# A change to a kernel

A Trainium2 kernel in Tile. Each change is traced through the code before it is run; then its result is given, and at the end why.

## The inputs

From the reference program:

~~~python
D_MODEL = 1024
BATCH = 1
SEQ = 128
DEPTH = 1
DEC_BATCH = 1
DEC_SEQ = 2048
PAST_LEN = 128
GRID_W = 64
MIX_WIDTH = D_MODEL
A_WIDTH = MIX_WIDTH // 2
B_WIDTH = MIX_WIDTH - A_WIDTH
HEAD_DIM = 64
A_HEADS = A_WIDTH // HEAD_DIM
DECAY_LORA = 64
ICLR_LORA = 64
IN_WIDTH = 4 * A_WIDTH + 4 * B_WIDTH
IN_SPLITS = tuple(int(s) for s in np.cumsum([A_WIDTH] * 4 + [B_WIDTH] * 3))
NORM_EPS = 1e-6
GN_EPS = 64e-5
kernel_name = "bidir_rwkv7_shortconv_hybrid_dit_step"
_drawn_inputs = setup_inputs
def setup_inputs(seed: int = 0) -> dict:
    key = jax.random.key(seed)
    ks = jax.random.split(key, 32)
    f32 = jnp.float32
    L = DEPTH
    def nrm(k, shape, s):
        return jax.random.normal(k, shape, f32) * s
    return {
        "x_prompt": nrm(ks[0], (BATCH, SEQ, D_MODEL), 1.0),
        "x_sample": nrm(ks[1], (DEC_BATCH, DEC_SEQ, D_MODEL), 1.0),
        "c": nrm(ks[2], (DEC_BATCH, D_MODEL), 1.0),
        "state_wkv": nrm(ks[3], (DEC_BATCH, DEPTH, 2, A_HEADS, HEAD_DIM, HEAD_DIM), 0.5),
        "c_ctx": nrm(ks[4], (D_MODEL,), 1.0),
        "w_ada": nrm(ks[5], (L, D_MODEL, 3 * D_MODEL), 0.5 * D_MODEL ** -0.5),
        "b_ada": nrm(ks[6], (L, 3 * D_MODEL), 0.02),
        "norm_g": 1.0 + nrm(ks[7], (L, D_MODEL), 0.02),
        "w_in": nrm(ks[8], (L, D_MODEL, IN_WIDTH), D_MODEL ** -0.5),
        "shift_mu": jax.random.uniform(ks[9], (L, 3, A_WIDTH), f32),
        "decay_w0": jax.random.uniform(ks[10], (L, 2, A_WIDTH), f32, -4.0, 1.0),
        "decay_down": nrm(ks[11], (L, 2, D_MODEL, DECAY_LORA), D_MODEL ** -0.5),
        "decay_up": nrm(ks[12], (L, 2, DECAY_LORA, A_WIDTH), 0.5 * DECAY_LORA ** -0.5),
        "iclr_bias": nrm(ks[13], (L, 2, A_WIDTH), 0.5),
        "iclr_down": nrm(ks[14], (L, 2, D_MODEL, ICLR_LORA), D_MODEL ** -0.5),
        "iclr_up": nrm(ks[15], (L, 2, ICLR_LORA, A_WIDTH), 0.5 * ICLR_LORA ** -0.5),
        "kk_scale": 0.85 + nrm(ks[16], (L, A_WIDTH), 0.05),
        "ka_scale": 1.0 + nrm(ks[17], (L, A_WIDTH), 0.05),
        "bonus_rk": nrm(ks[18], (L, A_WIDTH), 0.1),
        "gn_w": 1.0 + nrm(ks[19], (L, A_WIDTH), 0.02),
        "gn_b": nrm(ks[20], (L, A_WIDTH), 0.02),
        "conv_w": nrm(ks[21], (L, 3, B_WIDTH), 3.0 ** -0.5),
        "w_out": nrm(ks[22], (L, MIX_WIDTH, D_MODEL), MIX_WIDTH ** -0.5),
        "final_g": 1.0 + nrm(ks[23], (D_MODEL,), 0.02),
    }
def setup_inputs(seed=0):
    import zlib
    import numpy as np
    out = dict(_drawn_inputs(seed))
    spreads = {}
    factors = {'state_wkv': 8.0, 'gn_w': 8.0, 'gn_b': 8.0, 'final_g': 2.904}
    for name, (base, spread) in spreads.items():
        noise = np.random.default_rng([zlib.crc32(name.encode()), seed]).standard_normal(out[name].shape)
        drawn = base * np.exp(spread * noise) if base else spread * noise
        out[name] = __import__('jax').numpy.asarray(drawn.astype(out[name].dtype))
    for name, factor in factors.items():
        out[name] = (out[name] * factor).astype(out[name].dtype)
    return out
~~~

## The kernel

This version passes the check below. Parts that the changes do not touch are left out, as marked.

~~~python
import numpy as np
from contextlib import ExitStack
import concourse.bass as bass
from concourse import mybir
from concourse.masks import make_identity
F32 = mybir.dt.float32
F32R = mybir.dt.float32r
BF16 = mybir.dt.bfloat16
AF = mybir.ActivationFunctionType
ALU = mybir.AluOpType
PSUM = bass.MemoryType.PSUM
DRAM = bass.MemoryType.DRAM
NT = 2176
NCTX = 128
BLK = [(0, 384), (384, 384), (768, 384), (1152, 384), (1536, 384), (1920, 256)]
THIRD = [(0, 1), (2, 3), (4, 5)]
DEC = 0.6065306597126334
V_MU, V_W0, V_IB, V_KK, V_KA, V_RK, V_GW, V_GB, V_CW, V_NG, V_BSH, V_BSC, V_C, V_CC = (
    0, 12, 20, 28, 32, 36, 40, 44, 48, 60, 68, 76, 84, 92)
NV = 100
D_MU1, D_MUH, D_W0H, D_IBH, D_KA2, D_RKQ, D_GWH, D_GBH, D_CWH = 0, 12, 24, 32, 40, 44, 48, 52, 56
ND = 68
class Ctx:
    pass
def place(d, h):
    x = 1 - h if d == 0 else h
    return slice(x * 64, x * 64 + 64)
class Pool:
    def __init__(self, K, name, side, bufs=1, space=None):
        kw = dict(space=space) if space else {}
        self.cm = K.tc.tile_pool(name=name, bufs=bufs, side=side, reuse_waits="tile", **kw)
        self.tile = self.cm.__enter__().tile
    def close(self):
        self.cm.__exit__(None, None, None)
def phase1(K):
    nc, tc, A, S = K.nc, K.tc, K.A, K.S
    V, G, P, T = nc.vector, nc.gpsimd, nc.scalar, nc.tensor
# ... lines 38 to 46 left out
    idt = cp.tile([128, 128], F32, name="idt")
    make_identity(nc, idt)
    vec = cp.tile([128, NV], F32, name="vec")
    nc.sync.dma_start(vec[:], A["vec"])
    ones = tp.tile([128, 128], F32, tag="pv", name="ones", bufs=1)
    nc.sync.dma_start(ones[:], A["cst"][:, 0:128])
    onr = cp.tile([128, 128], F32R, name="onr")
    V.tensor_copy(onr[:], ones[:])
    onf = cp.tile([128, 128], F32R, name="onf")
    V.tensor_scalar(onf[:], ones[:], 0.0, 1.0, ALU.mult, ALU.add)
    smask = ca.tile([128, 384], BF16, name="smask")
    eps = cp.tile([128, 1], F32, name="eps")
    V.memset(eps[:], 1e-6)
    nln2 = cp.tile([128, 1], F32, name="nln2")
    V.memset(nln2[:], -0.6931471805599453)
    dv = cp.tile([128, ND], F32, name="dv")
    def ts(o, i, s1, s2=None, o0=ALU.mult, o1=ALU.add, eng=V):
        if s2 is None:
            eng.tensor_scalar(o, i, s1, None, o0)
        else:
            eng.tensor_scalar(o, i, s1, s2, o0, o1)
# ... lines 68 to 75 left out
    def vcol(i):
        return vec[:, i:i + 1]
    def dcol(i):
        return dv[:, i:i + 1]
    def load_up():
        raw = ta_.tile([128, 2, 2, 512], F32, tag="x", name="upraw", bufs=1)
        for h in range(2):
            nc.sync.dma_start(raw[h * 64:h * 64 + 64], A["wup"].rearrange("n (d p) c -> p n d c", d=2))
        parts = ca.tile([128, 8, 512], F32R, tag="upx", name="ups")
        hi, lo = [parts[:, i:i + 4].rearrange("p (n d) c -> p n d c", d=2) for i in (0, 4)]
        for n in range(2):
            V.tensor_copy(hi[:, n], raw[:, n])
            V.tensor_tensor(lo[:, n], raw[:, n], hi[:, n].bitcast(F32), ALU.subtract)
            for d in range(2):
                up[n, d] = (hi[:, n, d], lo[:, n, d])
    kept = set()
    late = []
    def load_w(cb):
        w = wp.tile([128, 2, 8, 128], F32R, tag="w", name=f"w{cb}_{K.u()}", bufs=4)
        if cb in kept:
            nc.sync.dma_start(w[:].bitcast(F32), S["wsp"][cb])
            return w
        raw = wp.tile([128, 8, 128], F32, tag="wr", name=f"wr{cb}_{K.u()}", bufs=2)
        nc.sync.dma_start(raw[:], A["win"][cb])
        P.copy(w[:, 0], raw[:])
        V.tensor_tensor(w[:, 1], raw[:], w[:, 0].bitcast(F32), ALU.subtract)
        nc.sync.dma_start(S["wsp"][cb], w[:].bitcast(F32))
        kept.add(cb)
        return w
    def run(gen):
        for _ in gen:
            pass
    def make_h(j, x):
        t0, n = BLK[j]
        xt, rt = x
        hh = (hr if j in (0, 3) else hl).tile([128, 2, 8, 384], F32R, tag="h", name=f"h{j}")
# ... lines 112 to 123 left out
    def dense(w, hh, n, nm):
        ps = pmm.tile([128, 384], F32, tag="mm", name=f"mm{nm}_{K.u()}")
        products(ps, w, hh, n, range(8))
        return ps
    def products(ps, w, hh, n, ks):
        for k in ks:
            T.matmul(ps[:, :n], w[:, 0, k], hh[:, 0, k, :n], start=k == 0, stop=False)
            T.matmul(ps[:, :n], w[:, 0, k], hh[:, 1, k, :n], start=False, stop=False)
            K.dense = T.matmul(ps[:, :n], w[:, 1, k], hh[:, 0, k, :n], start=False, stop=k == 7).ins
    sc = cp.tile([128, 8, 2], F32, name="silu_c")
    th = tp.tile([128, 8, 2], F32, tag="silth", name="silth")
# ... lines 135 to 139 left out
    def load_x(j, pool=ta_, tag="x"):
        t0, n = BLK[j]
        xt = pool.tile([128, 8, 384], F32, tag=tag, name=f"x{j}")
        nc.sync.dma_start(xt[:, :, :n], A["xt"].rearrange("(k p) t -> p k t", p=128)[:, :, t0:t0 + n])
        return xt
    scp = cp.tile([128, 8, 32], F32, name="scp")
    G.memset(scp[:], 0.0)
    V.tensor_copy(scp[:, :, 0:2], sc[:])
    sel = cp.tile([128, 2], F32, name="sel")
    nc.sync.dma_start(sel[:], A["cst"][:, 512:514])
    def mod_rows(ps, wt, ks):
        for i, k in enumerate(ks):
            q = 32 * (k % 4)
            T.matmul(ps[q:q + 32, :], scp[:, k, :], wt[:, i, :], start=k < 4, stop=k >= 4)
    def parts_of(t_, n, nm, eng):
        hi = ta_.tile([128, 384], F32R, tag="hsh", name=f"hsh{nm}", bufs=1)
        lo = ta_.tile([128, 384], F32R, tag="vt", name=f"hsl{nm}", bufs=1)
        P.copy(hi[:, :n], t_[:, :n])
        eng.tensor_tensor(lo[:, :n], t_[:, :n], hi[:, :n].bitcast(F32), ALU.subtract)
        return hi, lo
    def part_sum(o, t_, n, nm, eng=G):
        hi, lo = parts_of(t_, n, nm, eng)
        ps = pax.tile([128, 384], F32, tag="ax", name=f"ps{nm}")
        T.matmul(ps[:, :n], o[:], hi[:, :n], start=True, stop=False)
        T.matmul(ps[:, :n], o[:], lo[:, :n], start=False, stop=True)
        return ps
    def norm(*a):
        run(norm_steps(*a))
        return xb[a[0]]
    def norm_steps(j, xt, eng=G):
        t0, n = BLK[j]
        acc = ta_.tile([128, 384], F32, tag="kk" if j == 1 else "nrm", name=f"ssq{j}", bufs=1)
        P.activation(acc[:, :n], xt[:, 0, :n], AF.Square)
        for k in range(1, 8):
            sq = ta_.tile([128, 384], F32, tag="t", name=f"sqx{j}_{k}", bufs=2)
# ... lines 175 to 184 left out
    hsl = [hr.tile([128, 8, 512], F32, tag="h", name="wadas0")]
    hsl += [hl.tile([128, 12, 512], F32, tag="h", name=f"wadas{i}") for i in range(1, 3)]
# ... lines 187 to 190 left out
    def first_products(ws, ks):
        n = BLK[0][1]
        if ks[0] == 0:
            psf.extend(pmm.tile([128, 384], F32, tag="mm", name=f"mmf{i}_{K.u()}") for i in range(len(ws)))
        for ps, w in zip(psf[-len(ws):], ws):
            products(ps, w, hs[0], n, ks)
    psm = {}
    for i, b in enumerate((0, 2, 1, 3)):
        pr = pmm.tile([128, 512], F32, tag="mm", name=f"psrow{b}")
# ... lines 200 to 210 left out
        rows = tp.tile([128, 512], F32, tag="pv", name=f"modrow{b}", bufs=1)
        V.tensor_copy(rows[:], pr[:])
        hf = b % 2
        if hf not in psm:
            psm[hf] = pax.tile([128, 8, 2], F32, tag="ax", name=f"psmod{hf}")
        for cb in range(4):
            T.matmul(psm[hf][:, b // 2 * 4 + cb, :], rows[:, cb * 128:(cb + 1) * 128], sel[:], start=True, stop=True)
        if b >= 2:
            gs = cp.tile([128, 4, 2], F32, name=f"gs{hf}")
            sh = cp.tile([128, 4, 2], F32, name=f"sh{hf}")
# ... lines 221 to 227 left out
        if i == 1:
            h0 = make_h(0, xb[0])
            while next(h0) < 4:
                pass
            xb[1] = norm(1, x1, V)
            first_products(wlora, range(4))
    run(h0)
    first_products(ws0, range(4))
    first_products(wlora + ws0, range(4, 8))
    NRAW = 2
    rawl = [cp.tile([128, 6, 66], F32, name=f"rawl{i}") for i in range(NRAW)]
    rawc = [cp.tile([128, 130], F32, name=f"rawc{i}") for i in range(1)]
# ... lines 240 to 245 left out
    NPP = 1
    pp = [[ca.tile([128, 6, 65], F32, name=f"pp{d}_{i}") for i in range(NPP)] for d in range(2)]
# ... lines 248 to 250 left out
    carry = cp.tile([128, 2, 3, 64], F32, name="vcarry")
    cnt = dict(raw=0, rawc=0, pp=0)
    def rot(lst, key):
        i = cnt[key]
        cnt[key] = i + 1
        return lst[i % len(lst)]
    def lat_off(j):
        return 128 if j == 0 else 0
    def shifted(ps, j, mi, g, nm, bufs=2):
        t0, n = BLK[j]
        lo = lat_off(j)
        R = (n - lo) // 64
        rp = rot(rawl, "raw")
        P.copy(rp[:, :R, 1:65], ps[:, lo:n].rearrange("p (r c) -> p r c", c=64))
        q1 = tp.tile([128, 384], F32, tag="q1", name=f"q1{nm}_{K.u()}", bufs=2)
        P.activation(q1[:, :n], ps[:, :n], AF.Identity, scale=dcol(D_MU1 + mi * 4 + g))
        s = tp.tile([128, 384], F32, tag="sh", name=f"sh{nm}_{K.u()}", bufs=2)
# ... lines 268 to 272 left out
        o = ta_.tile([128, 384], F32, tag="or" if nm == "v" else f"o{nm}", name=f"o{nm}_{K.u()}", bufs=bufs)
        V.scalar_tensor_tensor(o[:, :n], s[:, :n], dcol(D_MUH + mi * 4 + g), q1[:, :n], ALU.mult, ALU.add)
        return o
    def spill(name, g, j, t_, nm):
        t0, n = BLK[j]
        nc.sync.dma_start(S[name][g * 128:(g + 1) * 128, t0:t0 + n], t_[:, :n])
# ... lines 279 to 281 left out
    def pair():
        npair[0] += 1
        nm = f"pair{npair[0]}"
        if late and npair[0] % 2:
            return wp.tile([128, 2, 384], F32, tag="wr", name=nm, bufs=2)
        return ta_.tile([128, 2, 384], F32, tag="sp", name=nm, bufs=2)
    def spill2(d, k, g, j, t_):
        t0, n = BLK[j]
        nc.sync.dma_start(S[f"ops{d}"][k:k + 2, g * 128:(g + 1) * 128, t0:t0 + n].rearrange("k p t -> p k t"), t_[:, :, :n])
    def staging(t_):
        npair[1] += 1
        if len(late) == 1:
            return wp.tile([128, 384], F32, tag="wr", name=f"stage{npair[1]}", bufs=2)
        if late:
            k = npair[1] % 8 * 384
            return spare[0][:, k:k + 384]
        return t_
    def triangles(g, j, todo):
        t0, n = BLK[j]
        nch, c0 = n // 64, t0 // 64
        ps = [pax.tile([128, 6, 64], F32, tag="ax", name=f"psA{g}_{j}_{x[0]}") for x in todo]
        for u in range(nch):
            us = slice(u * 64, u * 64 + 64)
            for h in range(2):
                r = slice(h * 64, h * 64 + 64)
                for p_, (d, al, be, _) in zip(ps, todo):
                    x, y = (be, al) if d == 0 else (al, be)
                    T.matmul(p_[place(d, h), u, :], x[r, us], y[r, us], start=True, stop=True)
        for p_, (d, _, _, t_) in zip(ps, todo):
            o = t_[:, :].rearrange("p (k u i) -> p k u i", k=2, i=32)
            P.copy(o[:, :, :nch], p_[:, :nch].rearrange("p u (k i) -> p k u i", k=2))
# ... lines 313 to 316 left out
    def mixA(g, j, ws, hh, lw, pre):
# ... lines 318 to 320 left out
        if j % 2 == 0:
            pcsum[g] = tp.tile([128, 2, 12], F32, tag="pcs", name=f"pcs{g}_{j}", bufs=2)
        pcs = pcsum[g]
        tl = lambda tag, b=1: (tp if tag == "sg" else ta_).tile([128, 384], F32, tag=tag, name=f"{tag}_{g}_{j}_{K.u()}", bufs=b)
# ... lines 325 to 337 left out
        rS = shifted(psr or dense(wr_, hh, n, "r"), j, 0, g, "r", 1)
        kds, todo = [], []
        for d in range(2):
            cs = slice(g * 128, g * 128 + 128)
            def lup(which):
                ps = pmm.tile([128, 384], F32, tag="mm", name=f"up{which}_{K.u()}")
                hi, lo = up[which, d]
                x = lw[which * 2 + d]
                T.matmul(ps[:, :n], hi[:, cs], x[:, :n], start=True, stop=False)
                T.matmul(ps[:, :n], lo[:, cs], x[:, :n], start=False, stop=True)
                return ps
# ... lines 349 to 379 left out
            spill2(d, 2 - 2 * d, g, j, kb)
            todo.append((d, al, be, staging(ta)))
            if not late or d:
                triangles(g, j, todo)
                todo = []
            kds.append(kd)
        if j % 2:
# ... lines 387 to 394 left out
    def gateA(g, j, ws, hh, bsum):
        t0, n = BLK[j]
        nch = n // 64
        tl = lambda tag, b=1: (tp if tag == "sg" else ta_).tile([128, 384], F32, tag=tag, name=f"{tag}_{g}_{j}_{K.u()}", bufs=b)
        wv, wg = ws
        vS = shifted(dense(wv, hh, n, "v"), j, 2, g, "v", 1)
        psv = pax.tile([128, 3, 128], F32, tag="ax", name=f"psv{g}_{j}")
        for i in range(n // 128):
            T.transpose(psv[:, i, :], vS[:, i * 128:(i + 1) * 128], idt[:])
        vt = (wp if late else ta_).tile([128, 3, 128], F32, tag="wr" if late else "vt", name=f"vt{g}_{j}", bufs=2 if late else 1)
# ... lines 405 to 409 left out
        mn = ta_.tile([128, 3, 2], F32, tag="vmean", name=f"vmean{g}_{j}", bufs=1)
# ... lines 411 to 424 left out
    def convB(g, j, ws, hh):
        t0, n = BLK[j]
        lo = lat_off(j)
        R = (n - lo) // 64
# ... lines 429 to 431 left out
        ct = tp.tile([128, 384], F32, tag="q1", name=f"ct{g}_{j}", bufs=2)
# ... lines 433 to 435 left out
        def taps(o, prev, mid, nxt):
            ts(o, mid, cw[1])
            if prev is not None:
                V.scalar_tensor_tensor(o, prev, cw[0], o, ALU.mult, ALU.add)
            if nxt is not None:
                V.scalar_tensor_tensor(o, nxt, cw[2], o, ALU.mult, ALU.add)
        o = tp.tile([128, 7, 64], F32, tag="ob", name=f"ob{g}_{j}", bufs=2)
# ... lines 443 to 453 left out
        pv = tp.tile([128, 8, 64], F32, tag="pv", name=f"pv{g}_{j}", bufs=1)
# ... lines 455 to 471 left out
    def gateB(g, j, ws, hh, conv):
# ... lines 473 to 475 left out
        R = (n - lo) // 64
# ... lines 477 to 479 left out
        sg = tp.tile([128, 384], F32, tag="sg", name=f"sgb{g}_{j}", bufs=2)
# ... lines 481 to 483 left out
        bsv = tp.tile([128, 7, 64], F32, tag="pv", name=f"bsv{g}_{j}", bufs=1)
# ... lines 485 to 499 left out
    def gate_rows():
        for b in range(2):
            pr = pmm.tile([128, 512], F32, tag="mm", name=f"psgr{b}")
            for k2 in range(4):
                wt = wp.tile([128, 2, 512], F32, tag="wr", name=f"wgate{b}{k2}", bufs=2)
# ... lines 505 to 507 left out
            rows = tp.tile([128, 512], F32, tag="pv", name=f"gaterow{b}", bufs=1)
# ... lines 509 to 511 left out
            pg = pmm.tile([2, 512], F32, tag="mm", name=f"psgate{b}")
            T.matmul(pg[:], sel[:], rows[:], start=True, stop=True)
            gr = tp.tile([2, 512], F32, tag="pv", name=f"gate{b}", bufs=1)
# ... lines 515 to 518 left out
    def lora_down(j, wd, wi, pre):
        n = BLK[j][1]
        nm = j % 2
        lw = [ta_.tile([128, 384], F32R, tag=f"lw{i}_{nm}", name=f"lw{i}_{j}") for i in range(4)]
        for which, (w, fn) in enumerate(((wd, AF.Tanh), (wi, AF.Copy))):
            ps = pre[which] if pre else dense(w, hs[j], n, f"l{which}")
            f = tp.tile([128, 384], F32, tag="q1", name=f"lf{which}_{j}", bufs=2)
# ... lines 526 to 532 left out
    def coming(j, j2):
        yield from norm_steps(j, load_x(j))
        yield from make_h(j, xb[j])
        yield from norm_steps(j2, load_x(j2))
    for t3, js in enumerate(THIRD):
        wd, wi = wlora if t3 == 0 else (load_w(32), load_w(33))
        lws, pre, conv, sums = {}, {}, {}, {}
        if t3:
            late.append(t3)
        more = coming(*THIRD[t3 + 1]) if t3 < 2 else iter(())
        WA, WB = ((4, 0), (8, 12)), ((20, 24), (28, 16))
        early = gate_rows() if t3 == 0 else iter(())
        def prepare(j):
            if j not in hs:
                if t3 == 0:
                    pre[0] = psf[2:]
                    mraw = ta_.tile([128, 384], F32, tag="t", name="smaskraw", bufs=2)
                    nc.sync.dma_start(mraw[:], A["cst"][:, 128:512])
                    V.tensor_copy(smask[:], mraw[:])
                run(make_h(j, xb[j]))
            lws[j] = lora_down(j, wd, wi, psf[:2] if j == 0 else None)
        def turn(h, ga, gb):
            nonlocal more
            wa = [load_w(cb + ga) for cb in WA[h]] if t3 or ga or h else ws0
            first = t3 and not ga and not h
            wb = [load_w(cb + gb[0]) for cb in WB[gb[1]]] if gb and not first else []
            for j in js:
# ... lines 560 to 565 left out
                if ga:
                    next(more, None)
                if wb:
                    partB(gb[0], j, gb[1], wb)
                next(early, None)
                if ga:
                    next(more, None)
                if ga == 3 and h and j == js[0] and t3 < 2:
                    run(more)
                    j2 = THIRD[t3 + 1][1]
                    more = make_h(j2, xb[j2])
            if first and gb:
                wb = [load_w(cb + gb[0]) for cb in WB[gb[1]]]
                for j in js:
                    partB(gb[0], j, gb[1], wb)
        def partB(g, j, h, wb):
            if h == 0:
                conv[g, j] = convB(g, j, wb, hs[j])
            else:
                gateB(g, j, wb, hs[j], conv.pop((g, j)))
# ... lines 586 to 589 left out
        if t3 == 2:
            spare.append(ta_.tile([128, 3072], F32, tag="x", name="stages", bufs=1))
            early = K.ahead1(hr.tile([128, 6144], F32, tag="h", name="inv"))
        for g in range(4):
            turn(0, g, (g, 0) if t3 < 2 else {1: (0, 0), 3: (0, 1)}.get(g))
            turn(1, g, (g, 1) if t3 < 2 else None)
        run(more)
        run(early)
        if t3 == 2:
            for p in (pax, ta_, hr, ca):
                p.close()
            early = K.early()
            for g in (1, 2, 3):
                for h in range(2):
                    wb = [load_w(cb + g) for cb in WB[h]]
                    for j in js:
                        partB(g, j, h, wb)
                        next(early, None)
        for _ in early:
            pass
    for p in (pmm, tp, hl, wp, cp):
        p.close()
def layout(I):
    f = lambda n: np.asarray(I[n], np.float32)
    x = np.ascontiguousarray(np.concatenate([f("x_prompt")[0], f("x_sample")[0]], 0))
    xt = np.ascontiguousarray(x.T)
    w = f("w_in")[0]
    dn = [np.concatenate([f(n)[0, 0], f(n)[0, 1]], 1) for n in ("decay_down", "iclr_down")]
    w = np.concatenate([w] + dn, 1)
    win = np.ascontiguousarray(w.reshape(8, 128, 34, 128).transpose(2, 1, 0, 3))
    wup = np.stack([f("decay_up")[0].reshape(128, 512), f("iclr_up")[0].reshape(128, 512)])
    wada = np.ascontiguousarray(f("w_ada")[0].reshape(8, 128, 6, 512).transpose(2, 1, 0, 3))
    b = f("b_ada")[0]
    rows = [f("shift_mu")[0].reshape(-1), f("decay_w0")[0].reshape(-1), f("iclr_bias")[0].reshape(-1), f("kk_scale")[0],
            f("ka_scale")[0], f("bonus_rk")[0], f("gn_w")[0], f("gn_b")[0], f("conv_w")[0].reshape(-1), f("norm_g")[0],
            b[:1024], b[1024:2048], f("c")[0], f("c_ctx")]
    vec = np.ascontiguousarray(np.concatenate(rows).reshape(NV, 128).T)
    cst = np.zeros((128, 516), np.float32)
    cst[:64, :64] = 1
    cst[64:, 64:128] = 1
    for s in range(2):
        cst[s::32, 512 + s] = 1
        cst[np.arange(128) // 32 % 2 == s, 514 + s] = 1
    cst[:, 128:512] = (np.arange(384) % 64 != 0).astype(np.float32)
    return dict(x=x, xt=xt, win=win, wup=wup, wada=wada, vec=vec, cst=cst)
SCR = {}
for _d in range(2):
    SCR[f"ops{_d}"] = (4, 512, NT)
SCR.update(pc=(512, 2, 34), vt=(4, 64, 34, 128), sg=(512, NT), q=(512, NT), mixT=(1024, NT))
NST = 17
LA = 3
ROUND = "f b L L S u b S b S S U S T U S L S B S L B B".split()
ROUND_END = "f b L L u S b S b S U S T U S L L S B S B B S".split()
def phase2(K):
    nc, tc, A, S = K.nc, K.tc, K.A, K.S
    V, G, P, T = nc.vector, nc.gpsimd, nc.scalar, nc.tensor
    D = nc.sync.dma_start
    B = Ctx()
    O = Ctx()
    O.line = False
    O.n = 0
    O.scaled = O.last = O.solved = None
    H = (slice(0, 64), slice(64, 128))
    def setup_first():
        O.r0 = Pool(K, "p2r0", "right")
        O.rI = Pool(K, "p2rI", "right")
        O.fg = Pool(K, "p2fg", "right")
        O.pm = Pool(K, "p2m", "right", 2, PSUM)
        O.p2 = None
        one = O.r0.tile([128, 706], F32, name="consts")
        D(one[:], A["one"])
        B.mF = one[:, 0:256].rearrange("p (i t) -> p i t", t=128)
        B.mE, B.mG = [one[:, k:k + 128].rearrange("p (i t) -> p i t", t=64) for k in (256, 384)]
        B.I2, B.idt, B.hm = one[:, 512:576], one[:, 576:704], one[:, 704:706]
        B.ops, B.low = {}, {}
        stage_place(O.r0, 0)
        B.hold = [O.r0.tile([128, 2, 8, 64], F32, tag=f"o2{d}", name=f"o2{d}", bufs=1) for d in range(2)]
        B.fg = [O.fg.tile([128, 2, 3, 2, 8, 64], F32, name=f"fg{d}") for d in range(2)]
        for d in range(2):
            for x in range(2):
                for h in range(2):
                    V.tensor_copy(B.fg[d][H[h], x, 0, h], B.I2[H[h]].unsqueeze(1).broadcast_to((64, 8, 64)))
        B.zb = O.r0.tile([128, 2, 8, 64], F32, tag="zb", name="zb", bufs=1)
    def stage_place(pool, i):
        B.ops[i] = [pool.tile([128, 2, 8, 64], F32, tag=f"o{i}{d}", name=f"o{i}{d}", bufs=1) for d in range(2)]
        B.low[i] = pool.tile([128, 2, 8, 32], F32, tag=f"a{i}", name=f"a{i}", bufs=1)
    def spare(name, dt, tag):
        pool = O.rI if tag == "ab" else O.l1 if tag[:2] in ("ab", "o1", "o3") else O.r0
        return pool.tile([128, 1024], dt, tag=tag, name=name, bufs=1)
    def setup_rest():
        D = P.dma_start
# ... lines 681 to 685 left out
        vec = cp.tile([128, 4], F32, name="vec2")
        D(vec[:], A["vec"][:, V_GW:V_GW + 4])
        B.gwh = cp.tile([128, 4], F32, name="gwh")
        V.tensor_scalar(B.gwh[:], vec[:], 0.5, None, ALU.mult)
        B.geps = cp.tile([128, 1], F32, name="geps")
        V.memset(B.geps[:], 64e-5)
        B.pc = cp.tile([64, 2, 8, 34], F32, name="pc")
# ... lines 693 to 696 left out
        B.ops[2] = B.hold
        B.low[2] = O.l1.tile([128, 2, 8, 32], F32, tag="a2", name="a2", bufs=1)
    def ps_tile(shape, name):
        O.n += 1
        if O.pm is not None and (O.n % 5 < 2 or O.p2 is None):
            return O.pm.tile(shape, F32, tag="m", name=name)
        return O.p2.tile(shape, F32, tag="s", name=name)
    def copy(dst, src, negate=False):
        if negate:
            P.activation(dst, src, AF.Copy, scale=-1.0)
        else:
            P.copy(dst, src)
    def behind(r, ins):
        if ins is not None:
            tc.add_manual_dep(r.ins, ins.name, mybir.DependencyInfo(mybir.DependencyClass.NoSync, mybir.DependencyReason.DATA), reason="order")
    def mm(*a, **k):
        r = T.matmul(*a, start=True, stop=True, **k)
        K.first = r.ins
        if O.line:
            behind(r, O.last)
            O.last = r.ins
    def tr(*a):
        r = T.transpose(*a)
        if O.line:
            behind(r, O.last)
            O.last = r.ins
    def tl(shape, tag, b, pool=None, dt=F32):
        return (pool or O.l0).tile(shape, dt, tag=tag, name=f"{tag}_{K.u()}", bufs=b)
# ... lines 725 to 729 left out
    def half(g, n):
        h = n if g.d == 0 else 1 - n
        return slice(h * 4, h * 4 + 4)
    def partL(s, after=None):
        st = Ctx()
        st.g = []
        st.low = B.low[s % (LA + 1)]
        for gi, (d, units, blk) in enumerate(stages[s]):
            g = Ctx()
            st.g.append(g)
            g.d, g.units, g.blk = d, units, blk
            g.ops = B.ops[s % (LA + 1)][d]
            src = S[f"ops{d}"][0:4:3]
            if blk is None:
                for k in range(2):
                    D(g.ops[:, k].rearrange("p (g u) t -> p g (u t)", u=2), src[k, :, 0:128].rearrange("(g p) t -> p g t", p=128))
            else:
                p, c0 = units[0]
                D(g.ops[:].rearrange("p k u t -> p k (u t)"), src[:, p * 128:(p + 1) * 128, c0 * 64:(c0 + 8) * 64].rearrange("k p t -> p k t"))
        for gi, g in enumerate(st.g):
            src = S["lo"][g.d]
            if g.blk is None:
                D(st.low[:, gi].rearrange("r (p u) i -> r p (u i)", u=2), src[:, 0:2].rearrange("(p r) u i -> r p (u i)", r=128))
            else:
                p, c0 = g.units[0]
                behind(D(st.low[:, gi], src[p * 128:p * 128 + 128, c0:c0 + 8]), after)
        return st
    def partI(s, after=None):
        if s < 6:
            ab = B.hold[s % 2][:].rearrange("p k u t -> p (k u t)").rearrange("p (j i) -> p j i", i=32)
        else:
            ab = tl([128, 32, 32], "ab2" if s % 2 else "ab", 1, O.l1 if s % 2 else O.rI)
        load_I(s, ab, after or O.scaled)
        solve(s, ab, tl([128, 16, 32], "zt", 2, O.rI), tl([128, 512], "ztmp", 1, O.rI), tl([128, 16], "dgp", 1, O.rI), O.solved)
# ... lines 764 to 766 left out
        for _ in range(4):
# ... lines 768 to 776 left out
    def load_I(s, ab, after):
        for gi, (d, units, blk) in enumerate(stages[s]):
            for h in range(2):
                dst = ab[h * 64 + gi * 32:h * 64 + gi * 32 + 32].rearrange("p j i -> p (j i)")
                if blk is None:
                    src = S["at"][d, :, 0:2].rearrange("p u s b j i -> p (u s b) (j i)")
                else:
                    src = S["at"][d, units[0][0], units[0][1]:units[0][1] + 8].rearrange("u s b j i -> (u s b) (j i)")
                behind(D(dst, src), after)
    def solve(*a):
        for _ in solve_steps(G, *a):
            pass
# ... lines 789 to 810 left out
    def by_vector(s, d):
        x = [B.fg[d][:, k, 2].rearrange("p h u t -> p (h u t)") for k in range(2)]
        ab = x[0].rearrange("p (j i) -> p j i", i=32)
        load_I(s, ab, K.dense)
        yield
        yield from solve_steps(V, s, ab, x[1][:, 0:512].rearrange("p (a b) -> p a b", b=32), x[1][:, 512:1024],
                               O.rI.tile([128, 16], F32, tag="dgv", name=f"dgv{s}", bufs=1), K.dense)
    def first_states(g, D):
        for u, (p, c) in enumerate(g.units):
            if g.blk is None and c == g.d:
                G.memset(g.sv[0:64, u], 0.0)
            elif g.blk is not None and c == (2 if g.d == 0 else 33):
                D(g.sv[0:64, u], S["sti"][:, g.d, 2 * p:2 * p + 2, :])
    def center_states():
        x = O.rI.tile([64, 16, 64], F32, tag="ab", name="st0", bufs=1)
        D(x[:], A["st0"].rearrange("k d h v -> k (d h) v"))
        mn = O.rI.tile([64, 16], F32, tag="dgp", name="st0mean", bufs=1)
        V.tensor_reduce(mn[:], x[:], mybir.AxisListType.X, ALU.add)
        V.tensor_scalar(mn[:], mn[:], -1.0 / 64, None, ALU.mult)
        V.tensor_tensor(x[:], x[:], mn[:].unsqueeze(2).broadcast_to((64, 16, 64)), ALU.add)
        D(S["sti"].rearrange("k d h v -> k (d h) v"), x[:])
    def load_v(dst, units, D):
        p, c0 = units[0]
        if p == units[-1][0]:
            D(dst.rearrange("t u h v -> t u (h v)"), S["vt"][p, :, c0:c0 + 8])
        else:
            D(dst.rearrange("t (g u) h v -> t g (u h v)", u=2), S["vt"][:, :, 0:2].rearrange("g t u c -> t g (u c)"))
    def load_half(g, us, D):
        p, c0 = g.units[us.start]
        src = S[f"ops{g.d}"][1:3]
        for h in range(2):
            dst = B.fg[g.d][H[h], :, g.op, h, us].rearrange("c k u t -> c k (u t)")
            if g.blk is not None:
                D(dst, src[:, p * 128 + h * 64:p * 128 + h * 64 + 64, c0 * 64:(c0 + 4) * 64].rearrange("k c t -> c k t"))
            else:
                for k in range(2):
                    D(dst[:, k].rearrange("c (g t) -> c g t", t=128), src[k, :, 0:128].rearrange("(g h c) t -> h c g t", h=2, c=64)[h][:, p:p + 2])
    def states(s, st):
        D = nc.sync.dma_start if s else P.dma_start
        for g in st.g:
            g.sv = tl([128, 8, 2, 64], "sv", 4)
            load_v(g.sv[64:128], g.units, D)
            first_states(g, D)
    def partW(s, st):
        D = nc.sync.dma_start if s else P.dma_start
# ... lines 856 to 869 left out
            def product(k, x, nm):
                ps = [ps_tile([128, 4, 128], f"ps{nm}{s}_{gi}_{n}") for gi in range(2)]
                for i in range(4):
                    for gi, g in enumerate(st.g):
                        u = half(g, n).start + i
                        for h in range(2):
                            mm(ps[gi][place(g.d, h), i, :].rearrange("p (b t) -> p b t", b=2), g.ops[H[h], k, u, :], B.fg[g.d][H[h], x, g.io, h, u])
                return ps
# ... lines 878 to 915 left out
    pend = []
    def partB(s, st):
        for n in range(2):
            px = [ps_tile([128, 4, 128], f"psX{s}_{gi}_{n}") for gi in range(2)]
            for i in range(4):
                for gi, g in enumerate(st.g):
                    u = half(g, n).start + i
                    for h in range(2):
                        r = place(g.d, h)
                        mm(px[gi][H[1 - h], i, :], B.zb[r, gi, u, :], g.F[n][r, i, :])
            for gi, g in enumerate(st.g):
                for h in range(2):
                    copy(g.fs[H[1 - h], g.io, h, half(g, n)], px[gi][H[1 - h]].rearrange("p u (b t) -> p b u t", b=2), True)
            yield
            for h2 in range(2):
                for gi, g in enumerate(st.g):
                    if h2 == 0:
                        g.E.append(tl([128, 4, 2, 128], "E", 4))
                    us = half(g, n)
                    k = (h2 if g.d == 0 else 1 - h2) * 2
                    lt, rt = (g.fs, g.gs) if g.d == 0 else (g.gs, g.fs)
                    pe = ps_tile([128, 2, 2, 128], f"psE{s}_{gi}_{n}{h2}")
                    for i in range(2):
                        u = us.start + k + i
                        for hd in range(2):
                            for x in range(2):
                                mm(pe[H[x], i, hd, :].rearrange("p (b t) -> p b t", b=2), lt[:, x * g.op, hd, u], rt[:, g.io, hd, u])
                    to = lambda c: g.E[n][:, k:k + 2, :, c].rearrange("p a b c -> p (a b) c")
                    of = lambda c: pe[:].rearrange("p a b c -> p (a b) c")[:, :, c]
                    V.tensor_tensor(to(H[1]), of(H[1]), B.mE[:, g.d].unsqueeze(1).broadcast_to((128, 4, 64)), ALU.mult)
                    copy(to(H[0]), of(H[0]))
                yield
    def partS(s, st, nxt):
        sp = {}
        for i in range(8):
            for gi, g in enumerate(st.g):
                d = g.d
                ctx = g.blk is None
                u = i % 4 * 2 + i // 4 if ctx else i
                u = u if d == 0 else 7 - u
                p, c = g.units[u]
                lastc = c == ((1 if d == 0 else 0) if ctx else (33 if d == 0 else 2))
                sv = g.sv
                n, k = (u // 4 if d == 0 else 1 - u // 4), u % 4
                m, q = (u % 2, u // 2) if ctx else (u // 4, u % 4)
                if i == 0 and not ctx and gi in held:
                    G.tensor_copy(sv[0:64, u], held.pop(gi)[:])
                if i % 4 == 0:
                    sp[gi] = O.pS.tile([128, 4, 2, 64], F32, tag="S", name=f"psS{s}_{gi}_{i}")
                for hd in range(2):
                    for x in H:
                        mm(sp[gi][x, q, hd, :], g.E[n][:, k, hd, x], sv[:, u, hd, :])
                if not (lastc and not ctx):
                    if ctx and lastc:
                        so = tl([64, 2, 64], "so", 2)
                        dst = so[:]
                    elif (not ctx) and i == 7:
                        if nxt.g[gi].blk is None:
                            held[gi] = tl([64, 2, 64], "held", 2)
                            dst = held[gi][:]
                        else:
                            dst = nxt.g[gi].sv[0:64, 0 if d == 0 else 7]
                    else:
                        dst = sv[0:64, u + (1 if d == 0 else -1)]
                    r = V.tensor_tensor(dst, sp[gi][0:64, q], B.pc[0:64, d, 2 * p:2 * p + 2, c:c + 1].broadcast_to((64, 2, 64)), ALU.mult)
                    O.scaled = r.ins
                    if ctx and lastc:
                        D(S["nst"][:, d, 2 * p:2 * p + 2, :], so[:])
                if i % 4 == 3:
                    outputs(g.units[0][0], g.blk, m, sp[gi])
            yield
# ... lines 987 to 1001 left out
    def finish(p, blk, y):
# ... lines 1003 to 1008 left out
        def fetch(nm, t_):
            if blk is None:
                D(t_[:].rearrange("p (g t) -> p g t", t=128), S[nm][:, 0:128].rearrange("(g p) t -> p g t", p=128))
            else:
                D(t_[:], S[nm][p * 128:(p + 1) * 128, t0:t0 + 512])
# ... lines 1014 to 1046 left out
        else:
            D(S["mixT"][p * 128:(p + 1) * 128, t0:t0 + 512], o[:])
        K.mixed[blk] = K.mixed.get(blk, 0) + 1
        yield
    sts = {}
    K.mixed = {}
    def early():
# ... lines 1054 to 1056 left out
        B.back = O.solved
        vec = (x for k in range(2) for x in by_vector(3 + k, k))
        next(vec)
        yield
        sts[0] = partL(0, K.dense)
        next(vec)
        yield
        W, uu, bb = partW(0, sts[0]), partU(0, sts[0]), partB(0, sts[0])
        for gen in (W, W, uu, uu, uu):
            next(gen, None)
            next(vec, None)
            next(vec, None)
            yield
        partI(5, B.back)
        for gen in (bb, W, W):
            next(gen, None)
            next(vec, None)
            yield
        for _ in vec:
            pass
        B.bb = bb
    def main():
        setup_rest()
        run = lambda gen: [None for _ in gen]
        states(0, sts[0])
        sts[1] = partL(1)
        bb = B.bb
        O.line = True
        next(bb)
        sts[2] = partL(2, K.first)
        partI(6, K.first)
        next(bb)
        sts[LA] = partL(LA, K.first)
        partI(7, O.solved)
        tail = iter(())
        for s in range(NST):
            st = sts.pop(s)
            more = s + 1 < NST
            nil = iter(())
            W, uu = (partW(s + 1, sts[s + 1]), partU(s + 1, sts[s + 1])) if more else (nil, nil)
            own, bb = bb, partB(s + 1, sts[s + 1]) if more else nil
            todo = [pend.pop(0) for _ in range(len(pend) if s > NST - 4 else min(1, len(pend)))]
            if s == NST - 3:
                O.pm.close()
                O.pm = None
                K.weights()
                tail = K.ahead()
            if s == NST - 1:
                run(own)
                O.line = False
                O.fg.close()
                run(tail)
                tail = K.tail()
                for f in todo:
                    run(f)
            gens = dict(L=W, b=own, u=uu, U=uu, B=bb, S=partS(s, st, sts.get(s + 1)))
            for c in (ROUND if s < NST - 2 else ROUND_END if more else "S" * 8):
                if c == "f":
                    for f in todo:
                        for _ in range(3):
                            next(f, None)
                elif c == "T":
                    for f in todo:
                        run(f)
                else:
                    next(gens[c])
                    if c == "S":
                        next(tail, None)
            if s + LA + 1 < NST:
                sts[s + LA + 1] = partL(s + LA + 1)
            if 1 <= s and s + 7 < NST:
                partI(s + 7)
        for f in pend:
            for _ in f:
                pass
        for p in (O.pS, O.p2):
            p.close()
        K.rest(tail)
        for p in (O.l1, O.l0, O.rI, O.r0):
            p.close()
    K.early, K.main, K.spare, K.ahead1 = early, main, spare, ahead1
def layout2(I):
    f = lambda n: np.asarray(I[n], np.float32)
    st0 = np.ascontiguousarray(f("state_wkv")[0, 0].transpose(3, 0, 1, 2))
    r = np.arange(64)
    one = np.ones((64, 64), np.float32)
    m = np.ones((128, 6, 128), np.float32)
    row, col = r[:, None], r[None, :]
    for i, c in ((0, col < row), (1, col <= row), (2, col >= row), (3, col <= row), (4, col >= row), (5, col > row)):
        m[64:, i, 64:] = c
        if i in (0, 1, 4, 5):
            m[:64, i, 64:] = c
    i2 = np.concatenate([np.eye(64, dtype=np.float32)] * 2, 0)
    hm = np.zeros((128, 2), np.float32)
    for k in range(2):
        hm[np.arange(128) // 32 % 2 == k, k] = 1
    return dict(st0=st0, one=np.concatenate([m[:, :2].reshape(128, 256), m[:, 2:, 64:].reshape(128, 256), i2, np.eye(128, dtype=np.float32), hm], 1))
SCR2 = dict(at=(2, 4, 34, 2, 2, 32, 32), lo=(2, 512, 34, 32), zt=(NST, 2, 16, 2, 2, 16, 32), nst=(64, 2, 8, 64), sti=(64, 2, 8, 64))
def phase3(K):
    nc, tc, A, S = K.nc, K.tc, K.A, K.S
    V, G, P, T = nc.vector, nc.gpsimd, nc.scalar, nc.tensor
    D = nc.sync.dma_start
    O = Ctx()
    wk = {}
    CONV, ATT = (4, 5, 6, 7), (0, 1, 2, 3)
    TILES = [5, 6, 7, 8, 9, 10, 11, 12, 0, 13, 14, 15, 16, 1, 2, 3, 4]
    AHEAD = TILES[:2]
    z0 = {}
    def load_raw(k):
        raw = O.r.tile([128, 1024], F32, tag="raw", name=f"woraw{k}", bufs=2)
        D(raw[:], A["wout"][k * 128:(k + 1) * 128, :])
        return raw
    def load_k(k, hi, lo, eng, raw=None):
        copy = P.copy if raw is None else G.tensor_copy
        raw = raw or load_raw(k)
        copy(hi[:], raw[:])
        eng.tensor_tensor(lo[:], raw[:], hi[:].bitcast(F32), ALU.subtract)
        wk[k] = (hi, lo)
    def load_m(pool, i, ks, b, copy=P.copy, eng=V):
        t0 = i * 128
        a = "c" if ks is CONV else "a"
        mx = O.r.tile([128, 4, 128], F32, tag="raw", name=f"mx{a}{i}", bufs=2)
        D(mx[:], S["mixT"].rearrange("(k p) t -> p k t", p=128)[:, ks[0]:ks[0] + 4, t0:t0 + 128])
        mh = pool.tile([128, 4, 128], F32R, tag=f"mh{a}", name=f"mh{a}{i}", bufs=b)
        ml = pool.tile([128, 4, 128], F32R, tag=f"ml{a}", name=f"ml{a}{i}", bufs=b)
        copy(mh[:], mx[:])
        eng.tensor_tensor(ml[:], mx[:], mh[:].bitcast(F32), ALU.subtract)
        return mh, ml
    def products(ps, ms, cs, ks, start, stop):
        mh, ml = ms
        for n, k in enumerate(ks):
            hi, lo = wk[k]
            T.matmul(ps[:], mh[:, n], hi[:, cs], start=start and n == 0, stop=False)
            T.matmul(ps[:], mh[:, n], lo[:, cs], start=False, stop=False)
            T.matmul(ps[:], ml[:, n], hi[:, cs], start=False, stop=stop and n == 3)
    HALF = [slice(0, 512), slice(512, 1024)]
    def weights():
        O.r = Pool(K, "p3r", "left")
        O.pr = Pool(K, "p3pr", "right", 2, PSUM)
        O.pu = O.pr
        O.raw = [load_raw(k) for k in CONV[:2]]
    def ahead():
        yield
        for n, k in enumerate(CONV):
            load_k(k, *[K.spare(f"wo{a}{k}", F32R, f"o{k - 3}{m}") if n < 2 else O.r.tile([128, 1024], F32R, name=f"wo{a}{k}") for m, a in enumerate("hl")], G, O.raw[n])
            if n < 2:
                O.raw.append(load_raw(CONV[n + 2]))
            yield
        for i in AHEAD:
            ms = load_m(O.r, i, CONV, 1, G.tensor_copy, G)
            if i not in z0:
                z0[i] = K.spare(f"z0_{i}", F32, "ab2" if z0 else "ab")
            for h in range(2):
                ps = O.pr.tile([128, 512], F32, tag="u", name=f"psa{i}_{h}")
                products(ps, ms, HALF[h], CONV, True, True)
                P.copy(z0[i][:, HALF[h]], ps[:])
                yield
    def tail():
        O.l = Pool(K, "p3l", "right")
        for k in ATT:
            load_k(k, *[K.spare(f"wo{a}{k}", F32R, ("o00", "o01", "o30", "o31", "zb")[k * 2 + n]) if k * 2 + n < 5 else O.l.tile([128, 1024], F32R, name=f"wo{a}{k}") for n, a in enumerate("hl")], G)
        gb = O.l.tile([128, 2, 1024], F32, name="gb")
        for s in range(2):
            D(gb[:, s], S["gate"][s:s + 1, :].broadcast_to((128, 1024)))
        fg = O.l.tile([128, 1024], F32, name="fg")
        D(fg[:], A["fg"].broadcast_to((128, 1024)))
        eps = O.l.tile([128, 1], F32, name="eps3")
        V.memset(eps[:], 1e-6)
        yield
        def tl(shape, tag, i, dt=F32, b=2):
            return O.l.tile(shape, dt, tag=tag, name=f"{tag}{i}", bufs=b)
        for i in TILES:
            t0 = i * 128
            mc = load_m(O.r, i, CONV, 1) if i not in z0 else None
            assert K.mixed[(i - 1) // 4 if i else None] == (4 if i else 1)
            ma = load_m(O.l, i, ATT, 2)
            xt = tl([128, 1024], "x3", i)
            D(xt[:], A["x"][t0:t0 + 128, :])
            z = tl([128, 1024], "z", i)
            s = 1 if i == 0 else 0
            ss = tl([128, 2], "ss", i)
            sq = tl([128, 512], "sq", i, b=1)
            last = i == TILES[-1]
            for n, cs in enumerate(HALF):
                ps = O.pu.tile([128, 512], F32, tag="u", name=f"psu{i}_{cs.start}")
                if mc:
                    products(ps, mc, cs, CONV, True, False)
                products(ps, ma, cs, ATT, not mc, True)
                if mc:
                    V.tensor_tensor(z[:, cs], ps[:], gb[:, s, cs], ALU.mult)
                else:
                    V.tensor_tensor(z[:, cs], ps[:], z0[i][:, cs], ALU.add)
                    V.tensor_tensor(z[:, cs], z[:, cs], gb[:, s, cs], ALU.mult)
                (V if last else G).tensor_tensor(z[:, cs], z[:, cs], xt[:, cs], ALU.add)
                P.activation(sq[:], z[:, cs], AF.Square, accum_out=ss[:, n:n + 1])
            V.tensor_tensor(ss[:, 0:1], ss[:, 0:1], ss[:, 1:2], ALU.add)
            P.activation(ss[:, 0:1], ss[:, 0:1], AF.Sqrt, bias=eps[:], scale=1.0 / 1024)
            V.reciprocal(ss[:, 0:1], ss[:, 0:1])
            for cs in HALF if last else [slice(0, 1024)]:
                V.scalar_tensor_tensor(z[:, cs], z[:, cs], ss[:, 0:1], fg[:, cs], ALU.mult, ALU.mult)
                D(S["y"][t0:t0 + 128, cs], z[:, cs])
            yield
    def rest(gen):
        O.pl = Pool(K, "p3pl", "left", 6, PSUM)
        O.pu = O.pl
        for _ in gen:
            pass
        for p in (O.pl, O.pr, O.l, O.r):
            p.close()
    K.weights, K.ahead, K.tail, K.rest = weights, ahead, tail, rest
def layout3(I):
    f = lambda n: np.asarray(I[n], np.float32)
    return dict(wout=np.ascontiguousarray(f("w_out")[0]), bgate=np.ascontiguousarray(f("b_ada")[:, 2048:]),
                fg=np.ascontiguousarray(f("final_g")[None]))
def build(nc, tc, A, outs):
    K = Ctx()
    K.nc, K.tc, K.A = nc, tc, A
    n = [0]
    def u():
        n[0] += 1
        return n[0]
    K.u = u
    K.S = dict(outs)
    for name, shape in {**SCR, **SCR2, "gate": (2, 1024)}.items():
        if name not in K.S:
# ... lines 1282 to 1287 left out
def kernel(**inputs):
# ... lines 1289 to 1291 left out
    L = {**layout(inputs), **layout2(inputs), **layout3(inputs)}
    nc = _bacc.Bacc("TRN2", target_bir_lowering=False, num_devices=1)
    arrays = {f"in_{k}": v for k, v in L.items()}
    A = {k: nc.dram_tensor(f"in_{k}", v.shape, F32, kind="ExternalInput").ap() for k, v in L.items()}
    outs = {"y": nc.dram_tensor("out_y", (NT, 1024), F32, kind="ExternalOutput").ap(),
            "nst": nc.dram_tensor("out_nst", (64, 2, 8, 64), F32, kind="ExternalOutput").ap()}
# ... lines 1298 to 1303 left out
~~~

## The check

Each version is built for the chip and then run in the instruction-level simulator with its race detector on. The run must end, and the outputs must be finite and agree with the reference within bounds. A version can fail by a data race, a semaphore race, a deadlock, NaN or inf, wrong values, a read of memory that it has not written, or a refusal by the build. The simulator fills memory that was never written with NaN and refuses most reads of bytes that still belong to an earlier tile. Tile gives a tile its slot at its first write; tiles of one tag take their slots in the order in which the code first writes them, while other ready work may be reordered; a deadlock over slots is found when the kernel is built.

## Change 1, to the kernel above

~~~diff
--- before.py
+++ after.py
@@ -638,8 +638,9 @@
 SCR.update(pc=(512, 2, 34), vt=(4, 64, 34, 128), sg=(512, NT), q=(512, NT), mixT=(1024, NT))
 NST = 17
 LA = 3
-ROUND = "f b L L S u b S b S S U S T U S L S B S L B B".split()
-ROUND_END = "f b L L u S b S b S U S T U S L L S B S B B S".split()
+ROUND = "f b L L u U S b S b U S b S b B L L T S B S B S B S B".split()
+ROUND_END = ROUND + ["B"]
+ROUND_LAST = "S b S b S b S b".split()
 def phase2(K):
     nc, tc, A, S = K.nc, K.tc, K.A, K.S
     V, G, P, T = nc.vector, nc.gpsimd, nc.scalar, nc.tensor
@@ -944,7 +945,7 @@
                     of = lambda c: pe[:].rearrange("p a b c -> p (a b) c")[:, :, c]
                     V.tensor_tensor(to(H[1]), of(H[1]), B.mE[:, g.d].unsqueeze(1).broadcast_to((128, 4, 64)), ALU.mult)
                     copy(to(H[0]), of(H[0]))
-                yield
+                    yield
     def partS(s, st, nxt):
         sp = {}
         for i in range(8):
@@ -1085,7 +1086,8 @@
         next(bb)
         sts[2] = partL(2, K.first)
         partI(6, K.first)
-        next(bb)
+        for _ in range(3):
+            next(bb)
         sts[LA] = partL(LA, K.first)
         partI(7, O.solved)
         tail = iter(())
@@ -1101,27 +1103,31 @@
                 O.pm = None
                 K.weights()
                 tail = K.ahead()
-            if s == NST - 1:
-                run(own)
+            gens = dict(L=W, b=own, u=uu, U=uu, B=bb, S=partS(s, st, sts.get(s + 1)))
+            def play(tokens):
+                for c in tokens:
+                    if c == "f":
+                        for f in todo:
+                            for _ in range(3):
+                                next(f, None)
+                    elif c == "T":
+                        for f in todo:
+                            run(f)
+                    else:
+                        next(gens[c])
+                        if c == "S":
+                            next(tail, None)
+            if more:
+                play(ROUND if s < NST - 2 else ROUND_END)
+            else:
+                play(ROUND_LAST)
                 O.line = False
                 O.fg.close()
                 run(tail)
                 tail = K.tail()
                 for f in todo:
                     run(f)
-            gens = dict(L=W, b=own, u=uu, U=uu, B=bb, S=partS(s, st, sts.get(s + 1)))
-            for c in (ROUND if s < NST - 2 else ROUND_END if more else "S" * 8):
-                if c == "f":
-                    for f in todo:
-                        for _ in range(3):
-                            next(f, None)
-                elif c == "T":
-                    for f in todo:
-                        run(f)
-                else:
-                    next(gens[c])
-                    if c == "S":
-                        next(tail, None)
+                play("S" * 4)
             if s + LA + 1 < NST:
                 sts[s + LA + 1] = partL(s + LA + 1)
             if 1 <= s and s + 7 < NST:
~~~

### Trace

1. Hunks in order.
 - Hunk 1: `ROUND` and `ROUND_END` get new token lists. `ROUND_LAST` is new. These set the issue order of partW (L), partU (u/U), partB (b/B), partS (S), finishing work (f/T).
 - Hunk 2: the second `yield` of partB moves from the `h2` loop into the `gi` loop. The tiles around it are tag "E" (bufs 4) and `psE` in PSUM.
 - Hunk 3: `main` advances stage 0's partB by three steps where it took one.
 - Hunk 4: the token loop becomes `play`. The last stage plays `ROUND_LAST`, then closes `O.fg`, runs the tail, then plays four S. `run(own)` is gone.

2. Yield count of partB. Before: per n one after the X copy and two in `h2`, so 3, total 6. After: per n 1 + 2·2 = 5, total 10. Numbered: 1 = X n=0; 2 = E n=0 h2=0 gi=0; 3 = h2=0 gi=1; 4 = h2=1 gi=0; 5 = h2=1 gi=1; 6 = X n=1; 7 to 10 = the same four for n=1.

3. Do the token counts match? `early` takes 1, `main` takes `next(bb)` and then 3, giving 5. `ROUND` is `f b L L u U S b S b U S b S b B L L T S B S B S B S B`: b five times, B five, S eight, L four, u/U three. The old list had L four and u/U three as well. So each stage enters with 5 steps done and `b` supplies 6 to 10. At s=15 `ROUND_END` has six B, so stage 16 enters with 6 done and `ROUND_LAST` supplies 7 to 10. S is 4 + 4. No StopIteration arises here.

4. Names inside `play`: `todo`, `gens` and `tail` are read from `main` at call time and `play` assigns none of them. `sts.get(17)` is None at the last stage, as it was. Python scoping is sound.

5. Does B of stage s+1 overwrite something own still reads? partB writes `g.fs[H[1 - h], g.io, h, half(g, n)]`. The identity is set up in slot 0 of `B.fg`, and E products read `lt[:, x * g.op, hd, u]`, so slot 0 is shared. The first B comes after the fifth b, so own's ten steps are all issued. The sixth B of `ROUND_END` also follows them. Closed by the position of `S b B`.

6. `B.zb`: read by X at steps 1 and 6. Step 6 is the first b, ahead of `u`. For stage 16, step 6 is the extra B, and no later partU exists. The new B comes after L L and all three u/U, which is the order `early` uses (W, W, uu, uu, uu, bb, W, W). The bodies of partU and most of partW are left out, but this relative order already occurs for stage 0.

7. `O.fg.close()` at the last stage: b steps 7 to 10 are played first, so no read of `B.fg` is issued after the close. partS reads `g.E`, `g.sv` and `B.pc`, not `B.fg`.

8. E slots: four tiles per stage (two n, two groups) in four buffers. Stage s+1's step 2 takes the slot of stage s's first E tile. It comes at the second B, after S number 5 for an ordinary stage, whose n=0 reads end at i=3. For a context stage, the n=0 tiles are also read at i=4 and 5, so S number 6 has not been issued when the second B is written. This raises a question about context stages, which need their own run.

9. Context order in partS. `u = i % 4 * 2 + i // 4 if ctx else i` gives u = 0, 2, 4, 6, 1, 3, 5, 7 for d=0, and `u if d == 0 else 7 - u` gives 7, 5, 3, 1, 6, 4, 2, 0 for d=1. With `n = u // 4` (or `1 - u // 4`), i=0 and 1 read E[0], while i=2 and 3 already read E[1]. So a context stage needs half n=1 complete before its fourth step.

10. Which E[1] entries, and who writes them? In partB `k = (h2 if g.d == 0 else 1 - h2) * 2`, writing `g.E[n][:, k:k + 2, ...]`.
 - d=0, i=2: u=4, k=0, written by h2=0.
 - d=0, i=3: u=6, k=2, written by h2=1.
 - d=1, i=2: u=3, n=1, k=3, written by h2=0 (k 2, 3).
 - d=1, i=3: u=1, n=1, k=1, written by h2=1 (k 0, 1).

11. Issue order around them in the old list: `b ... S u b S b S S`. That is X, S0, E h2=0 both groups, S1, E h2=1 both groups, S2, S3. Everything is written before S2.
 In the new list: b6, S0, b7 (h2=0 gi=0), S1, b8 (h2=0 gi=1), U, S2, b9 (h2=1 gi=0), S3, b10 (h2=1 gi=1). S2 is covered by b7 and b8. At S3, gi=0 is covered by b9, but gi=1's h2=1 quarter pair is issued only in b10, after S3. `ROUND_LAST` has the same order.

12. Is group gi=1 ever a context group? The `stages` list is not printed. partS hands states over with `nxt.g[gi].sv[0:64, 0 if d == 0 else 7]` and `held[gi]`, so each gi keeps one direction, and the two groups have separate `B.fg[g.d]`. Each direction must deliver `nst` at `if ctx and lastc`, so gi=1 has a context stage. The `held` path also shows context stages following ordinary ones in the same gi. Whatever stage it is, the S3/b10 order holds, stage 0 included, because it also enters with five steps done.

13. What does that read meet? `mm(sp[gi][x, q, hd, :], g.E[n][:, k, hd, x], sv[:, u, hd, :])` at i=3, gi=1 reads E[1][:, k] with two of its four k entries written. The tile has its slot from b8, so the build has a tile to address. Nothing has written those columns under this tile. Tile derives dependencies from traced accesses, so the later b10 write waits for the read, not the reverse. The bytes are the previous stage's E tile, or never-written memory if the slot is fresh.

14. The doubt in step 8: the context stage's E[0] read at S number 6 comes after the second B has taken that slot for gi=0 (sequence `T S B S B S`: S4, B2, S5). B1 is the X step before S4. B2 first-writes E n=0 gi=0 of the next stage into the slot of this stage's E[0] gi=0, while S5 reads u=3, n=0 for d=0. That read comes later in the code than the claim, so the release waits on S5. S5 and b2's tensor products are chained by `behind(r, O.last)` in TensorE order: psE of B2 precedes S5's matmul, but only E's Vector/Scalar write needs the release. With psE slots free this may resolve, or it may stall slots further on. It is possible, not certain, and the PE chain with few PSUM buffers makes it depend on unseen sizes.

15. Weighing. The generator counts, `zb`, `fs` and `O.fg` hold up. The certain fault is step 11: in a context stage the fourth S consumes the gi=1 block of E[1] one b too early, on every schedule, since no write of it precedes in the code. The simulator should refuse that read as bytes of an earlier tile or unwritten. A slot deadlock from step 14 ranks second, since the build would report it first but its cycle is not shown; NaN in an output comes after. The forecast is a read of memory not yet written by its own tile.

Verdict before the run: it reads memory that it has not written, or goes out of bounds (chance of passing: 7 in 100).

### Result

The version read memory that it had not written, or went out of bounds.

~~~text
RuntimeError: Attempt to read data for sbuf tensor E_1238_18450 (id: 1506) accessed memory that's potentially conflicting with
  - E_1214_17920 (line 725, 
~~~

## Trying a fix

Steps 10, 11 and 13 found this. The message refuses a read of `E_1238_18450` over bytes of the older `E_1214_17920`, both of tag "E"; the text is cut after line 725. The tenth partB step must precede the fourth S in `ROUND` and in `ROUND_LAST`.

~~~diff
--- before.py
+++ after.py
@@ -639,7 +639,7 @@
 NST = 17
 LA = 3
-ROUND = "f b L L u U S b S b U S b S b B L L T S B S B S B S B".split()
+ROUND = "f b L L u U S b S b U S b b S B L L T S B S B S B S B".split()
 ROUND_END = ROUND + ["B"]
-ROUND_LAST = "S b S b S b S b".split()
+ROUND_LAST = "S b S b S b b S".split()
 def phase2(K):
     nc, tc, A, S = K.nc, K.tc, K.A, K.S
~~~

With steps 9 and 10 before the fourth S, both groups' E[1] tiles are complete when a context stage's fourth S reads them. Token counts and the order of `ps_tile` calls stay the same. In a context stage the second B still claims an E slot before the sixth S reads the old tile. Its write should wait for that read without closing a cycle, since the failing version reached the simulator. The left-out partU and partW bodies could hide another fault, but a pass is the likelier outcome. Chance of passing: 77 in 100.

The patched version passed the check.

The run confirms the order `S b b S` in the simulator; the patched version was not run on a chip. The patch cures the fault but adds more order than needed. "must precede the fourth S in `ROUND` and in `ROUND_LAST`" is too wide: the first group's `E[1]` is ready anyway, eight context units fill one stage for the second, and ordinary stages read `E[0]` there. It gives up one interleaving of S and b per stage. The `ROUND_LAST` hunk was not tested alone. `ROUND_END` inherits the `ROUND` edit. The try's claim that the order of `ps_tile` calls stays the same also rests on the left-out body of `outputs`, which the fourth S calls.

## Why change 1 failed

The rule comes from the code and the message: the bytes of an sbuf tile must be written under that tile before a matmul such as this one reads them. What protected these lines before the change was the old lists, which played both n=1 E steps before the third S, and `run(own)`, which in the last stage came before every S. In ordinary stages i=3 reads `g.E[0]`, complete at entry. A chip would be harmed: the matmul precedes the write in program order, so it would use stale E values (not run).

The trace in hindsight. Step 11 decided it, after steps 9 and 10 worked out which block i=3 reads; step 13 then predicted bytes of an earlier tile. Those steps hold.

Step 12 inferred a context group at gi=1 from `nst` and `held`, since `stages` is not printed; the result supports it. Which stage number that is stays open, so the order was changed in every stage. Step 14 left a slot deadlock open and rested on unseen PSUM sizes. The patched version keeps the same tail, `S B S B S B S B` after `T`, and builds and runs, so that doubt is settled for the build and the simulator.

To carry over. When a generator's yields are split finer and its token list is rewritten, replay the list for the stage whose consumer visits units in another order, here the context stage, and check that each block is written before the step that reads it.
